# A change to a kernel

A Trainium2 kernel in Tile. Each change is traced through the code before it is run; then its result is given, and at the end why.

## The inputs

From the reference program:

~~~python
D_MODEL = 1024
BATCH = 1
SEQ = 256
DEPTH = 2
MLA_HEADS = 4
MLA_NOPE = 128
MLA_ROPE = 64
MLA_V = 128
MLA_Q_RANK = 384
MLA_KV_RANK = 256
ROPE_THETA = 10000.0
DIFF_HEADS = 4
DIFF_QK = 64
DIFF_V = 2 * DIFF_QK
MIX_WIDTH = MLA_HEADS * MLA_V + DIFF_HEADS * DIFF_V
IN_SIZES = (MLA_Q_RANK, MLA_KV_RANK, MLA_ROPE,
            DIFF_HEADS * 2 * DIFF_QK, DIFF_HEADS * 2 * DIFF_QK, DIFF_HEADS * DIFF_V)
IN_COLS = MLA_Q_RANK + MLA_KV_RANK + MLA_ROPE + 3 * DIFF_HEADS * 2 * DIFF_QK
NUM_BUCKETS = 32
MAX_DISTANCE = 128
D_FF_DENSE = 2816
N_EXPERTS = 8
TOP_K = 2
D_FF_EXPERT = 3584
N_DENSE = (DEPTH + 1) // 2
N_MOE = DEPTH // 2
DN_ALPHA = (2 * DEPTH) ** 0.25
DN_BETA = (8 * DEPTH) ** -0.25
BLOCK_Q = 128
kernel_name = "hybrid_mla_diffattn_deepnorm_moe"
_drawn_inputs = setup_inputs
def setup_inputs(seed: int = 0) -> dict:
    key = jax.random.key(seed)
    ks = jax.random.split(key, 24)
    def nrm(k, shape, scale):
        return jax.random.normal(k, shape, jnp.float32) * scale
    col_scale = jnp.concatenate([jnp.ones((IN_COLS - DIFF_HEADS * DIFF_V,), jnp.float32),
                                 jnp.full((DIFF_HEADS * DIFF_V,), DN_BETA, jnp.float32)])
    return {
        "x": nrm(ks[0], (BATCH, SEQ, D_MODEL), 1.0),
        "rel_bias": nrm(ks[1], (NUM_BUCKETS, DIFF_HEADS), 0.5),
        "w_in": nrm(ks[2], (DEPTH, D_MODEL, IN_COLS), D_MODEL ** -0.5) * col_scale,
        "mla_q_norm": 1.0 + nrm(ks[3], (DEPTH, MLA_Q_RANK), 0.02),
        "mla_kv_norm": 1.0 + nrm(ks[4], (DEPTH, MLA_KV_RANK), 0.02),
        "mla_w_uq": nrm(ks[5], (DEPTH, MLA_Q_RANK, MLA_HEADS * (MLA_NOPE + MLA_ROPE)), MLA_Q_RANK ** -0.5),
        "mla_w_uk": nrm(ks[6], (DEPTH, MLA_KV_RANK, MLA_HEADS * MLA_NOPE), MLA_KV_RANK ** -0.5),
        "mla_w_uv": nrm(ks[7], (DEPTH, MLA_KV_RANK, MLA_HEADS * MLA_V), MLA_KV_RANK ** -0.5 * DN_BETA),
        "diff_lambda": nrm(ks[8], (DEPTH, 4, DIFF_QK), 0.1),
        "diff_norm": 1.0 + nrm(ks[9], (DEPTH, DIFF_V), 0.02),
        "w_o": nrm(ks[10], (DEPTH, MIX_WIDTH, D_MODEL), MIX_WIDTH ** -0.5 * DN_BETA),
        "ln1_g": 1.0 + nrm(ks[11], (DEPTH, D_MODEL), 0.02),
        "ln1_b": nrm(ks[12], (DEPTH, D_MODEL), 0.02),
        "ln2_g": 1.0 + nrm(ks[13], (DEPTH, D_MODEL), 0.02),
        "ln2_b": nrm(ks[14], (DEPTH, D_MODEL), 0.02),
        "ffn_w_gate": nrm(ks[15], (N_DENSE, D_MODEL, D_FF_DENSE), D_MODEL ** -0.5 * DN_BETA),
        "ffn_w_up": nrm(ks[16], (N_DENSE, D_MODEL, D_FF_DENSE), D_MODEL ** -0.5 * DN_BETA),
        "ffn_w_down": nrm(ks[17], (N_DENSE, D_FF_DENSE, D_MODEL), D_FF_DENSE ** -0.5 * DN_BETA),
        "moe_router": nrm(ks[18], (N_MOE, D_MODEL, N_EXPERTS), D_MODEL ** -0.5),
        "moe_w_gate": nrm(ks[19], (N_MOE, N_EXPERTS, D_MODEL, D_FF_EXPERT), D_MODEL ** -0.5 * DN_BETA),
        "moe_w_up": nrm(ks[20], (N_MOE, N_EXPERTS, D_MODEL, D_FF_EXPERT), D_MODEL ** -0.5 * DN_BETA),
        "moe_w_down": nrm(ks[21], (N_MOE, N_EXPERTS, D_FF_EXPERT, D_MODEL), D_FF_EXPERT ** -0.5 * DN_BETA),
    }
def setup_inputs(seed=0):
    import zlib
    import numpy as np
    out = dict(_drawn_inputs(seed))
    spreads = {}
    factors = {'mla_q_norm': 8.0, 'mla_kv_norm': 8.0, 'diff_lambda': 4.604, 'diff_norm': 8.0}
    for name, (base, spread) in spreads.items():
        noise = np.random.default_rng([zlib.crc32(name.encode()), seed]).standard_normal(out[name].shape)
        drawn = base * np.exp(spread * noise) if base else spread * noise
        out[name] = __import__('jax').numpy.asarray(drawn.astype(out[name].dtype))
    for name, factor in factors.items():
        out[name] = (out[name] * factor).astype(out[name].dtype)
    return out
~~~

## The kernel

This version passes the check below. Parts that the changes do not touch are left out, as marked.

~~~python
import math
from contextlib import ExitStack, nullcontext
import numpy as np
import concourse.bass as bass
import concourse.bacc as bacc
import concourse.tile as tile
from concourse import mybir
from concourse.bass_utils import run_bass_kernel_spmd
from concourse.masks import make_identity
F32 = mybir.dt.float32
F32R = mybir.dt.float32r
BF16 = mybir.dt.bfloat16
I32 = mybir.dt.int32
AF = mybir.ActivationFunctionType
ALU = mybir.AluOpType
AX = mybir.AxisListType
PSUM = bass.MemoryType.PSUM
DRAM = bass.MemoryType.DRAM
P = 128
S = 256
D = 1024
KD = D // P
DEPTH = 2
HEADS = 4
NOPE, ROPE = 128, 64
QR, KVR = 384, 256
FF = 2816
E = 8
FE = 3584
RAW, RAW2 = 4, 2
ORDER = [3, 0, 1, 4, 5, 6, 7, 2]
BOUNDS = [32, 64, 96, 128, 160]
NBUCKET = 32
MAXDIST = 128
ALPHA = (2 * DEPTH) ** 0.25
NEG = -1.0e30
C_KV, C_KR, C_DQ, C_DK, C_DV = 384, 640, 704, 1216, 1728
_INS = ['x', 'rel_bias', 'w_in', 'mla_q_norm', 'mla_kv_norm', 'mla_w_uq', 'mla_w_uk', 'mla_w_uv',
# ... lines 39 to 57 left out
def bcast(ap, n=P):
    return bass.AP(tensor=ap.tensor, offset=ap.offset, ap=[[0, n]] + [list(d) for d in ap.ap])
class Route:
    def __init__(self, nc, a, pool, n_experts):
        self.nc, self.pool, self.n = nc, pool, n_experts
        gp, dve = nc.gpsimd, nc.vector
        self.rt = pool.tile([P, KD, E], F32, name="rt")
        self.rt_dram = a['moe_router'][0].rearrange("(k p) e -> p k e", p=P)
        self.iota = pool.tile([P, S], BF16, name="iota")
        gp.iota(self.iota, pattern=[[1, S]], base=0, channel_multiplier=0, allow_small_or_imprecise_dtypes=True)
        self.oh = pool.tile([P, 2, P], F32, name="oh")
    def fetch(self):
        self.nc.gpsimd.dma_start(self.rt, self.rt_dram)
    def logits(self, ps_pool, xT, ident, tmp):
        nc, gp, self.tmp = self.nc, self.nc.gpsimd, tmp
        dve, act, pe = nc.vector, nc.scalar, nc.tensor
        self.tri = tmp.tile([P, 2, P], BF16, name="tri")
# ... lines 75 to 77 left out
        self.low = tmp.tile([P, E, E], F32, name="low")
# ... lines 79 to 81 left out
        rh = tmp.tile([P, KD, E], F32R, name="rth")
        rl = tmp.tile([P, KD, E], F32R, name="rtl")
        act.activation(rh, self.rt, AF.Copy)
        dve.tensor_sub(rl, self.rt, rh.bitcast(F32))
        ps = ps_pool.tile([P, 512], F32, name="tr")
# ... lines 87 to 91 left out
        lt = tmp.tile([E, S], F32, name="lt")
        dve.tensor_copy(lt, ps[:E, :S])
        tp = ps_pool.tile([P, 512], F32, name="tr")
        for t in range(2):
            pe.transpose(tp[:, t * E:(t + 1) * E], lt[:, t * P:(t + 1) * P], ident[:E, :E])
        self.lg = tmp.tile([P, 2, E], F32, name="lg")
        dve.tensor_copy(self.lg.rearrange("p t e -> p (t e)"), tp[:, :2 * E])
    def choose(self):
        pool, dve, lg = self.pool, self.nc.vector, self.lg
        cmp = self.tmp.tile([P, 2, E, E], F32, name="cmp")
        eq = self.tmp.tile([P, 2, E, E], F32, name="eq")
        rank = self.tmp.tile([P, 2, E], F32, name="rank")
        self.maskf = pool.tile([P, 2, E], F32, name="maskf")
        self.maskb = pool.tile([P, 2, E], BF16, name="maskb")
# ... lines 106 to 116 left out
    def places(self, ps_pool):
        nc, pool, tri, maskb, lg = self.nc, self.pool, self.tri, self.maskb, self.lg
        dve, act, pe = nc.vector, nc.scalar, nc.tensor
        ps = ps_pool.tile([P, 512], F32, name="tr")
# ... lines 121 to 125 left out
        self.pos = pool.tile([P, 2, E], F32, name="pos")
        dve.tensor_copy(self.pos.rearrange("p t e -> p (t e)"), ps[:, :2 * E])
        kf = self.tmp.tile([P, E], F32, name="kf")
        self.kind = pool.tile([P, E], I32, name="kind")
# ... lines 130 to 134 left out
        nv = self.tmp.tile([P, 4], F32, name="nv")
        self.gate = gate = pool.tile([P, 2, E], F32, name="gate")
# ... lines 137 to 144 left out
    def kinds(self):
        return [self.nc.values_load(self.kind[0:1, e:e + 1], min_val=0, max_val=len(BOUNDS)) for e in range(self.n)]
def body(ctx, nc, tc, a, out, n_experts=E):
    sync, act, dve, pool, pe = nc.sync, nc.scalar, nc.vector, nc.gpsimd, nc.tensor
    const = ctx.enter_context(tc.tile_pool(name="const", bufs=1))
    raw = ctx.enter_context(tc.tile_pool(name="raw", bufs=RAW))
    dram = ctx.enter_context(tc.tile_pool(name="dram", bufs=1, space=DRAM))
    ident = const.tile([P, P], F32, name="ident")
    make_identity(nc, ident)
    neghalf = const.tile([P, 8], F32, name="neghalf")
    pool.memset(neghalf, -0.5)
    x_sb = const.tile([P, 2, D], F32, name="x_sb")
    def load(ap, src):
        sync.dma_start(ap, src)
        return ap
    def piece(src, parts=1):
        k, n = src.shape[1], src.shape[2]
        t = raw.tile([P, 4096], F32, name="piece")
        v = t[:, :k * n].rearrange("p (a b) -> p a b", b=n)
        for i in range(parts):
            ks = slice(i * k // parts, (i + 1) * k // parts)
            load(v[:, ks], src[:, ks])
        return v
    def rows(ap):
        return ap.rearrange("(k p) f -> p k f", p=P)
    ps_acc = ctx.enter_context(tc.tile_pool(name="ps_acc", bufs=4, space=PSUM))
    ps_mm = ctx.enter_context(tc.tile_pool(name="ps_mm", bufs=2, space=PSUM))
    ps_tr = ctx.enter_context(tc.tile_pool(name="ps_tr", bufs=2, space=PSUM))
    hd = const.tile([P, 2, 512], F32, name="hd")
    route = Route(nc, a, const, n_experts)
    attn = ExitStack()
    units = attn.enter_context(tc.tile_pool(name="units", bufs=1))
    pre = attn.enter_context(tc.tile_pool(name="pre", bufs=1))
    edge = ctx.enter_context(tc.tile_pool(name="edge", bufs=1, side="right"))
    with tc.tile_pool(name="split", bufs=4, side="right") as sp, \
            tc.tile_pool(name="work", bufs=1, side="right") as wk:
        for t in range(2):
            load(x_sb[:, t], a['x'][0, t * P:(t + 1) * P])
        rope = pre.tile([P, 2, 2, 32], F32, name="rope")
        buck = pre.tile([NBUCKET + 1, 2 * S], F32, name="cT0")
        relb = pre.tile([NBUCKET + 1, HEADS], F32, name="relb")
        lamp = pre.tile([P, DEPTH, 4, 64], F32, name="aT1")
        gq = pre.tile([P, DEPTH, 3], F32, name="gq")
        gkv = pre.tile([P, DEPTH, 2], F32, name="gkv")
        gd = pre.tile([P, DEPTH], F32, name="gd")
        bias = pre.tile([P, HEADS, S], F32, name="bias")
        mask = pre.tile([P, S], F32, name="mask")
        neglam = pre.tile([P, DEPTH], F32, name="neglam")
# ... lines 193 to 196 left out
        def small_operands():
            sync.dma_start(relb[:NBUCKET], a['rel_bias'])
            sync.dma_start(buck, a['c_bucket'])
            sync.dma_start(lamp, bcast(a['diff_lambda']))
            sync.dma_start(rope, a['c_rope'].rearrange("(t p) c d -> p t c d", p=P))
            with nc.allow_non_contiguous_dma(reason="a few hundred norm weights"):
                sync.dma_start(gq, a['mla_q_norm'].rearrange("l (k p) -> p l k", p=P))
                sync.dma_start(gkv, a['mla_kv_norm'].rearrange("l (k p) -> p l k", p=P))
                sync.dma_start(gd, a['diff_norm'].rearrange("l p -> p l"))
        def bias_tables():
            tabp = ps_tr.tile([P, 512], F32, name="tr")
            pe.matmul(tabp[:HEADS], relb, buck, start=True, stop=True)
            tab = pre.tile([HEADS, 2 * S], F32, name="cT1")
            dve.tensor_copy(tab, tabp[:HEADS])
            tabd = dram.tile([HEADS, 2 * S], F32, name="tabd")
            pool.dma_start(tabd, tab)
            shifted = pre.tile([P, HEADS, S], F32, name="aT0")
            pool.dma_start(shifted, bass.AP(tensor=tabd.tensor, offset=tabd.offset,
                                            ap=[[1, P], [2 * S, HEADS], [1, S]]))
            return shifted
        def bias_flipped(shifted):
            flip = pre.tile([P, P], F32, name="do")
# ... lines 219 to 221 left out
            for hp in range(2):
                fl = ps_tr.tile([P, 512], F32, name="tr")
# ... lines 224 to 226 left out
            lam = wk.tile([P, DEPTH, 2], F32, name="ss")
            lprod = pre.tile([P, DEPTH * 2, 64], F32, name="ropet")
# ... lines 229 to 238 left out
        def split_into(h, lo, src, after=None):
            hi = act.activation(h, src, AF.Copy)
            with tc.issue_after(after.ins) if after else nullcontext():
                return hi, dve.tensor_sub(lo, src, h.bitcast(F32))
        def split(src, after=None):
            k, n = src.shape[1], src.shape[2]
            h = sp.tile([P, 1024], F32R, name="wh")
            lo = sp.tile([P, 1024], F32R, name="wl")
            hv = h[:, :k * n].rearrange("p (a b) -> p a b", b=n)
            lv = lo[:, :k * n].rearrange("p (a b) -> p a b", b=n)
            split_into(hv, lv, src, after or (norm[-1] if norm else None))
            return hv, lv
        def edge_halves():
            e = edge.tile([P, 2048], F32, name="half")
            return e[:, :D], e[:, D:]
        def early_split(src, parts):
            pair = [p_.rearrange("p (a b) -> p a b", b=src.shape[2]).bitcast(F32R) for p_ in parts]
            split_into(*pair, src)
            return pair
        UNITS = ["qT", "kT", "v", "L0", "L1a", "L1b", "cq", "rk"]
        def unit(name):
            return units.tile([P, 1024], F32, name=name)
        def split_units(srcs):
            out_ = []
            for i, src in enumerate(srcs):
                pair = [unit(UNITS[2 * i + j])[:, :].rearrange("p (a b) -> p a b", b=src.shape[2]).bitcast(F32R)
                        for j in range(2)]
                split_into(*pair, src)
                out_.append(tuple(pair))
            return out_
        def mm3(ps, lt, rt, start, stop):
            pe.matmul(ps, lt[1], rt[0], start=start, stop=False)
            pe.matmul(ps, lt[0], rt[0], start=False, stop=False)
            pe.matmul(ps, lt[0], rt[1], start=False, stop=stop)
        def products(parts):
            for ps, lt, rt, start, stop in parts:
                pe.matmul(ps, lt[0], rt[0], start=start, stop=False)
                pe.matmul(ps, lt[0], rt[1], start=False, stop=False)
            for ps, lt, rt, start, stop in parts:
                pe.matmul(ps, lt[1], rt[0], start=False, stop=stop)
        def at(pair, *idx):
            return tuple(p[idx] for p in pair)
        ALL = slice(None)
        TS = [slice(t * P, (t + 1) * P) for t in range(2)]
        xT = [wk.tile([P, 2, KD, P], F32R, name=n) for n in ("xTh", "xTl")]
        mT = xT
        def to_xT(t, ps_pool=ps_tr, tag="tr"):
            for q in range(2):
                tp = ps_pool.tile([P, 512], F32, name=tag)
                for j in range(4):
                    k = 4 * q + j
                    pe.transpose(tp[:, j * P:(j + 1) * P], x_sb[:, t, k * P:(k + 1) * P], ident)
                last = split_into(*at(xT, ALL, t, slice(4 * q, 4 * q + 4)), tp.rearrange("p (k n) -> p k n", k=4))
            return last
        def power(dst, src, n):
            pool.tensor_tensor(dst, src, neghalf[:, :n], ALU.pow)
        def gain_bias(g, b, l):
            gt, bt = edge_halves()
            pool.dma_start(gt, bcast(a[g][l]))
            pool.dma_start(bt, bcast(a[b][l]))
            return gt, bt
        def layer_norm(t, gb, src):
            st = wk.tile([P, 2, 6], F32, name="st", bufs=2)
# ... lines 302 to 305 left out
            mv = wk.tile([P, 2], F32, name="mv", bufs=2)
            rs = wk.tile([P, 1], F32, name="rs", bufs=2)
# ... lines 308 to 316 left out
        def proj_T(pc, n, evac):
            for m in range(n):
                w = split(pc[:, :, m * P:(m + 1) * P])
                ps = ps_mm.tile([P, 512], F32, name="mm")
                for k in range(KD):
                    mm3(ps[:, :S], at(w, ALL, k), at(xT, ALL, ALL, k), k == 0, k == KD - 1)
                evac(m, ps[:, :S])
        def proj(pc, lT, kt, evac):
            ks, n = pc.shape[1], pc.shape[2]
            pss = [ps_acc.tile([P, 512], F32, name="acc") for _ in range(2)]
            for k0 in range(0, ks, 2):
                kn = min(2, ks - k0)
                w = split(pc[:, k0:k0 + kn])
                for k in range(k0, k0 + kn):
                    for t in range(2):
                        mm3(pss[t][:, :n], at(lT, ALL, t, kt + k), at(w, ALL, k - k0), k == 0, k == ks - 1)
            for t in range(2):
                evac(t, pss[t][:, :n])
        def bank(i):
            return ps_acc.tile([P, 512], F32, name="acc") if i // 2 % 2 else ps_mm.tile([P, 512], F32, name="mm")
        def copy_to(dst):
            return lambda i, ps: act.activation(dst[:, i], ps, AF.Copy)
        def out_proj(pss, lT, w, wk0, k, t, first, last):
            for hf in range(2):
                mm3(pss[t][hf], at(lT, ALL, t, k), at(w, ALL, wk0, slice(hf * 512, (hf + 1) * 512)), first, last)
        def mixer(l, begin):
# ... lines 343 to 348 left out
            pukv = raw.tile([P, 4096], F32, name="piece")
# ... lines 350 to 356 left out
            dv = pre.tile([P, 2, 512], F32, name="dv")
            slabs = [pdv[:, k:k + 2] for k in range(0, KD, 2)]
            ps = [ps_mm.tile([P, 512], F32, name="mm") for _ in range(2)]
            def values(t, k):
                return ps[t], at(xT, ALL, t, k), at(wdv[k // 2], ALL, k % 2), k == 0, k == KD - 1
# ... lines 362 to 378 left out
            cT = [pre.tile([P, 2, 5, P], F32, name=f"cT{j}").bitcast(F32R) for j in range(2)]
            cq = unit("cq")[:, :2 * QR].rearrange("p (t n) -> p t n", t=2)
            ck = pre.tile([P, 2, KVR], F32, name="ck")
            ss = wk.tile([P, 4], F32, name="ss")
# ... lines 383 to 385 left out
            def rotate(dst, src, t, n):
                c = rope[:, t, 0].unsqueeze(1).to_broadcast([P, n, 32])
                s = rope[:, t, 1].unsqueeze(1).to_broadcast([P, n, 32])
                tmp = pre.tile([P, 4, 2, 32], F32, name="ropet")
                sv = src.rearrange("p n (two d) -> p n two d", two=2)
                dv_ = dst.rearrange("p n (two d) -> p n two d", two=2)
                for hf in range(2):
                    dve.tensor_mul(dv_[:, :, hf], sv[:, :, hf], c)
                    dve.tensor_mul(tmp[:, :n, hf], sv[:, :, 1 - hf], s)
                dve.tensor_sub(dv_[:, :, 0], dv_[:, :, 0], tmp[:, :n, 0])
                dve.tensor_add(dv_[:, :, 1], dv_[:, :, 1], tmp[:, :n, 1])
            raw_c = [None] * 4
            def square_sum(i0, dst, n):
                def f(t, ps):
                    raw_c[i0 + t] = ps
                    act.activation(dst[:, t, :n], ps[:, :n], AF.Square, accum_out=ss[:, i0 + t:i0 + t + 1])
                return f
# ... lines 403 to 405 left out
            wuv = early_split(puv, [pre.tile([P, 1024], F32, name=f"aT{j}") for j in range(2)])
# ... lines 407 to 412 left out
            krr = pre.tile([P, 2, 2, 64], F32, name="qr")
            for t in range(2):
                dve.tensor_scalar(cq[:, t], raw_c[t], ss[:, t:t + 1], None, op0=ALU.mult)
                dve.tensor_scalar(ck[:, t, :KVR], raw_c[2 + t][:, :KVR], ss[:, 2 + t:3 + t], None, op0=ALU.mult)
                for j0, n, src, g in ((0, 3, cq, gq), (3, 2, ck, gkv)):
                    tp = ps_tr.tile([P, 512], F32, name="tr")
# ... lines 419 to 427 left out
                tp = ps_tr.tile([P, 512], F32, name="tr")
# ... lines 429 to 433 left out
            def transposed(src, dst, i):
                for kt in range(i + 1):
                    tp = ps_tr.tile([P, 512], F32, name="tr")
                    for h in range(HEADS):
                        pe.transpose(tp[:, h * P:(h + 1) * P], src[:, h, kt * P:(kt + 1) * P], ident)
                    act.activation(dst[kt][:, :, TS[i]], tp.rearrange("p (h n) -> p h n", h=HEADS), AF.Copy)
            def softmax(L):
                nm = wk.tile([P, 4], F32, name="nm", bufs=4)
                sm = wk.tile([P, 4], F32, name="sm", bufs=4)
                dve.tensor_reduce(nm, L, axis=AX.X, op=ALU.max, negate=True)
                for h in range(HEADS):
                    act.activation(L[:, h], L[:, h], AF.Exp, bias=nm[:, h:h + 1], accum_out=sm[:, h:h + 1])
                dve.reciprocal(sm, sm)
                return sm
            def query(h):
                w = split(puq[:, :, h * 192:h * 192 + P])
                ps = bank(h)
                for k in range(3):
                    mm3(ps[:, :S], at(w, ALL, k), at(cT, ALL, ALL, k), k == 0, k == 2)
                act.activation(qnT[:, h], ps[:, :S], AF.Copy)
            diff_L = []
            for i in range(2):
                kn = (i + 1) * P
                off = (1 - i) * P
                if i == 0:
                    L0 = unit("L0").rearrange("p (c h n) -> p c h n", c=2, h=HEADS)
                    L = [L0[:, c] for c in range(2)]
                else:
                    L = [unit(n).rearrange("p (h n) -> p h n", h=HEADS) for n in ("L1a", "L1b")]
# ... lines 463 to 493 left out
            wr = [sp.tile([P, 1024], F32R, name=n)[:, :768].rearrange("p (k h d) -> p k h d", k=3, h=HEADS)
# ... lines 495 to 498 left out
            for t in range(2):
                ps = ps_acc.tile([P, 512], F32, name="acc")
# ... lines 501 to 503 left out
                qr = pre.tile([P, HEADS, 64], F32, name="qr")
                rotate(qr, ps[:, :S].rearrange("p (h d) -> p h d", h=HEADS), t, HEADS)
                tp = ps_tr.tile([P, 512], F32, name="tr")
# ... lines 507 to 516 left out
            for t in range(2):
                ps = ps_acc.tile([P, 512], F32, name="acc")
                for k in range(2):
                    mm3(ps, at(cT, ALL, t, 3 + k), at(wuv, ALL, k), k == 0, k == 1)
                act.activation(v[:, t], ps, AF.Copy)
            aT = [pre.tile([P, HEADS, S], F32, name=f"aT{kt}") for kt in range(2)]
            for i in range(2):
                transposed(diff_L[i][0], aT, i)
                ps = ps_acc.tile([P, 512], F32, name="acc")
                for h in range(HEADS):
                    hs = slice(h * P, (h + 1) * P)
                    for kt in range(i + 1):
                        pe.matmul(ps[:, hs], aT[kt][:, h, TS[i]], dv[:, kt, hs], start=kt == 0, stop=kt == i)
                o = pre.tile([P, HEADS, P], F32, name="do")
                pv = ps.rearrange("p (h d) -> p h d", h=HEADS)
                sq = wk.tile([P, 4], F32, name="sq", bufs=2)
# ... lines 533 to 540 left out
                tp = ps_tr.tile([P, 512], F32, name="tr")
# ... lines 542 to 548 left out
            for i in range(2):
                kn = (i + 1) * P
                off = (1 - i) * P
                L = diff_L[i][1]
                pss = [ps_mm.tile([P, 512], F32, name="mm") for _ in range(2)]
                for hp in range(2):
                    os = [pss[hh][:, hp * S:hp * S + kn] for hh in range(2)]
                    for hh in range(2):
                        h = 2 * hp + hh
                        pe.matmul(os[hh], qnT[:, h, TS[i]], knT[:, h, :kn], start=True, stop=False)
                    for hh in range(2):
                        rs = slice(hh * 64, (hh + 1) * 64)
                        pe.matmul(os[hh], qrT[rs, hp, TS[i]], krT[rs, :kn], start=False, stop=True)
                for hh in range(2):
                    dve.scalar_tensor_tensor(
                        L.rearrange("p (hp hh) n -> p hh hp n", hh=2)[:, hh],
                        pss[hh].rearrange("p (h n) -> p h n", h=2)[:, :, :kn],
                        (NOPE + ROPE) ** -0.5, mask[:, off:off + kn].unsqueeze(1).to_broadcast([P, 2, kn]),
                        op0=ALU.mult, op1=ALU.add)
                sm = softmax(L)
                for h in range(HEADS):
                    dve.tensor_scalar(L[:, h], L[:, h], sm[:, h:h + 1], None, op0=ALU.mult)
                mla_L.append(L)
            gb = gain_bias('ln1_g', 'ln1_b', l)
            pss = [[ps_acc.tile([P, 512], F32, name="acc") for _ in range(2)] for _ in range(2)]
            def latent_values(i):
                ps = ps_mm.tile([P, 512], F32, name="mm")
                for h in range(HEADS):
                    hs = slice(h * P, (h + 1) * P)
                    for kt in range(i + 1):
                        pe.matmul(ps[:, hs], v[:, kt, hs], aT[kt][:, h, TS[i]], start=kt == 0, stop=kt == i)
                split_into(*at(mT, ALL, i, slice(0, 4)), ps.rearrange("p (h n) -> p h n", h=HEADS))
            for k in range(4):
                w = split(pwo[1][:, k:k + 1], first_scaled)
                for t in range(2):
                    out_proj(pss, mT, w, 0, 4 + k, t, k == 0, False)
                if k < 2:
                    transposed(mla_L[k], aT, k)
# ... lines 587 to 589 left out
            for t in range(2):
                for k in range(4):
                    out_proj(pss, mT, w[k], 0, k, t, False, k == 3)
            def finish(t):
                norm.append(layer_norm(t, gb, pss[t]))
                to_xT(t)
            return finish
        def dense_ffn(l, begin):
            gb = gain_bias('ln2_g', 'ln2_b', l)
            wg, wu, wd = rows(a['ffn_w_gate'][0]), rows(a['ffn_w_up'][0]), rows(a['ffn_w_down'][0])
            nf = FF // P
            chunks = [(0, 2)] + [(c0, 4) for c0 in range(2, nf, 4)]
            pss = None
            for c0, cn in chunks:
                cs = slice(c0 * P, (c0 + cn) * P)
                pc = [piece(w[:, :, cs]) for w in (wg, wu)]
                pd = piece(wd[:, c0:c0 + cn])
                hT = [pre.tile([P, 2, 4, P], F32, name=f"aT{j}").bitcast(F32R) for j in range(2)]
                if c0 == 0:
                    w = split_units([p_[:, k:k + 4] for p_ in pc for k in (0, 4)])
                    pst = [[p_.tile([P, 512], F32, name=n) for _ in range(2)] for p_, n in ((ps_mm, "mm"), (ps_acc, "acc"))]
                    for t in range(2):
                        begin(t)
                        ps = pst[t]
                        products([(ps[m][:, :S], at(xT, ALL, t, k), at(w[2 * m + k // 4], ALL, k % 4),
                                   k == 0, k == KD - 1) for m in range(2) for k in range(KD)])
                    for t in range(2):
                        ps = pst[t]
                        sg = wk.tile([P, S], F32, name="sg", bufs=2)
                        act.activation(sg, ps[0][:, :S], AF.Silu)
                        dve.tensor_mul(sg, sg, ps[1][:, :S])
                        tp = ps_tr.tile([P, 512], F32, name="tr")
                        for j in range(2):
                            pe.transpose(tp[:, j * P:(j + 1) * P], sg[:, j * P:(j + 1) * P], ident)
                        split_into(*at(hT, ALL, t, slice(0, 2)), tp[:, :S].rearrange("p (j n) -> p j n", j=2))
                    pss = [[ps_acc.tile([P, 512], F32, name="acc") for _ in range(2)] for _ in range(2)]
                else:
                    for j in range(cn):
                        ps = ps_mm.tile([P, 512], F32, name="mm")
                        for m in range(2):
                            w = split(pc[m][:, :, j * P:(j + 1) * P])
                            for k in range(KD):
                                mm3(ps[:, m * S:(m + 1) * S], at(w, ALL, k), at(xT, ALL, ALL, k), k == 0, k == KD - 1)
                        sg = wk.tile([P, S], F32, name="sg", bufs=2)
                        act.activation(sg, ps[:, :S], AF.Silu)
                        dve.tensor_mul(sg, sg, ps[:, S:])
                        split_into(*at(hT, ALL, ALL, j), sg.rearrange("p (t n) -> p t n", t=2))
                if c0 + cn < nf:
                    for j in range(cn):
                        w = split(pd[:, j:j + 1])
                        for t in range(2):
                            out_proj(pss, hT, w, 0, j, t, c0 + j == 0, False)
                else:
                    w = [split(pd[:, j:j + 1]) for j in range(cn)]
                    for t in range(2):
                        for j in range(cn):
                            out_proj(pss, hT, w[j], 0, j, t, False, j == cn - 1)
            def finish(t):
                norm.append(layer_norm(t, gb, pss[t]))
                to_xT(t)
            return finish
# ... lines 651 to 655 left out
        raw2 = ctx.enter_context(tc.tile_pool(name="raw2", bufs=RAW2))
        gate = ExitStack()
        units = gate.enter_context(tc.tile_pool(name="gate", bufs=1))
        tmp = gate.enter_context(tc.tile_pool(name="route", bufs=1))
        w0 = []
        for n in ('moe_w_gate', 'moe_w_up'):
            w0.append(piece(rows(a[n][0, ORDER[0]])[:, :, :512], 2))
        w0[0] = split_units([w0[0][:, k:k + 2] for k in range(0, KD, 2)])
        begin(0)
        w0[1] = [split(w0[1][:, k:k + 2]) for k in range(0, KD, 2)]
        def first_chunk(t, m):
            products([(ps[t][m], at(xT, ALL, t, k), at(w0[m][k // 2], ALL, k % 2), k == 0, k == KD - 1)
                      for k in range(KD)])
        def first_hidden(t):
            act.activation(hd[:, t], ps[t][0], AF.Silu)
            dve.tensor_mul(hd[:, t], hd[:, t], ps[t][1])
        ps = [[p_.tile([P, 512], F32, name=n) for _ in range(2)] for p_, n in ((ps_mm, "mm"), (ps_acc, "acc"))]
# ... lines 673 to 683 left out
        raw3 = ctx.enter_context(tc.tile_pool(name="raw3", bufs=2))
    moe(ctx, nc, tc, a, out, (raw, raw2, raw3, edge), x_sb, hd, route, ident, neghalf, (ps_acc, ps_mm, ps_tr), n_experts)
def moe(ctx, nc, tc, a, out, raws, x_sb, hd, route, ident, neghalf, psums, n_experts):
    sync, act, dve, pool, pe = nc.sync, nc.scalar, nc.vector, nc.gpsimd, nc.tensor
    ps_acc, ps_mm, ps_tr = psums
    sp = ctx.enter_context(tc.tile_pool(name="msplit", bufs=3))
    mc = ctx.enter_context(tc.tile_pool(name="mconst", bufs=1))
    wk = ctx.enter_context(tc.tile_pool(name="mwork", bufs=1))
    def split_into(h, lo, src):
        act.activation(h, src, AF.Copy)
        dve.tensor_sub(lo, src, h.bitcast(F32))
    acc = mc.tile([P, 2, D], F32, name="acc")
    iota, pos, gate = route.iota, route.pos, route.gate
    HS = [slice(0, 512), slice(512, D)]
    def bank(kind):
        p_, n = {"mm": (ps_mm, "mm"), "acc": (ps_acc, "acc"), "tr": (ps_tr, "tr")}[kind]
        return p_.tile([P, 512], F32, name=n)
    def widths(i):
        return [512, 1024, 1024, 1024] if i == 0 else [1024, 1024, 1024, 512]
    flow = []
    for i in range(n_experts):
        ws = widths(i)
        for c in range(len(ws) + 1):
            for m in range(3):
                cc = c if m < 2 else c - 1
                if 0 <= cc < len(ws) and not (i == 0 and cc == 0 and m < 2):
                    flow += [(i, cc, m, h) for h in range(ws[cc] // 256)]
    place = {u: q for q, u in enumerate(flow)}
    raw, raw2, raw3, edge = raws
    pieces = [pool_.tile([P, 4096], F32, name="piece") for pool_ in (raw, raw, raw2, raw2, raw, raw, raw3, raw3)]
    halves = [p_[:, n * 2048:(n + 1) * 2048] for p_ in pieces for n in range(2)] + [edge.tile([P, 2048], F32, name="half")]
    def view(u):
        i, c, m, h = u
        return halves[place[u] % len(halves)].rearrange("p (a b) -> p a b", b=widths(i)[c] if m < 2 else D)
    def fetch(q):
        if q >= len(flow):
            return
        i, c, m, h = u = flow[q]
        w = a[('moe_w_gate', 'moe_w_up', 'moe_w_down')[m]][0, ORDER[i]].rearrange("(k p) n -> p k n", p=P)
        width, off = widths(i)[c], sum(widths(i)[:c])
        v = view(u)
        k = v.shape[1]
        if m < 2:
            sync.dma_start(v, w[:, h * k:(h + 1) * k, off:off + width])
        elif width == 1024:
            w = a['moe_w_down'][0, ORDER[i]].rearrange("(b p j) n -> p b j n", p=P, j=2)
            sync.dma_start(v, w[:, off // 256 + h])
        else:
            k0 = off // P + h * k
            for p in range(2 if q + 1 == len(flow) else 1):
                n = k // 2 if q + 1 == len(flow) else k
                sync.dma_start(v[:, p * n:(p + 1) * n], w[:, k0 + p * n:k0 + (p + 1) * n])
    def done(u):
        fetch(place[u] + len(halves))
    latest = {}
    def picked(src, oh, j0, kind="tr"):
        tp = bank(kind)
        for j in range(4):
            for t in range(2):
                ins = pe.matmul(tp[:, j * P:(j + 1) * P], src[:, t, (j0 + j) * P:(j0 + j + 1) * P], oh[:, t],
                                  start=t == 0, stop=t == 1)
        latest["pick"] = ins
        return tp
    def four(tp):
        return tp.rearrange("p (k n) -> p k n", k=4)
    def onehot(dst, e, off, weight, n=P):
        for t in range(2):
            dve.tensor_scalar(dst[:, t].rearrange("p (g n) -> p g n", n=n),
                              iota[:, off:off + n].unsqueeze(1).to_broadcast([P, P // n, n]),
                              pos[:, t, e:e + 1], weight[:, t, e:e + 1], op0=ALU.is_equal, op1=ALU.mult)
    def shares(sc, e, off, n=P):
        onehot(oh, e, off, gate, n)
        places_of(sc)
    def places_of(sc):
        tp = bank("tr")
        for t in range(2):
            ins = pe.transpose(tp[:, t * P:(t + 1) * P], oh[:, t], ident)
        latest["sc"] = act.activation(sc, tp[:, :S], AF.Copy)
        return ins
    h_all = hd.rearrange("p a b -> p (a b)")
    def whole(tag, n=1024, pool_=wk):
        return pool_.tile([P, n], F32, name=tag)
    def part(tag, pool_=wk):
        return pool_.tile([P, 1024], F32R, name=tag)
    oh = route.oh
    backs = [mc.tile([P, S], F32, name=f"sc{n}") for n in range(2)]
    def scatter(sc, n, total, last=False):
        for t in range(2):
            for hf in range(2):
                pe.matmul(total[t][hf], sc[:n, t * P:(t + 1) * P], hd[:n, hf], start=False, stop=last)
    def bring(sc, e):
        pss = [[bank(k) for _ in range(2)] for k in ("tr", "acc")]
        for t in range(2):
            for hf in range(2):
                pe.matmul(pss[t][hf], sc[:, t * P:(t + 1) * P], hd[:, hf], start=True, stop=True)
        for t in range(2):
            for hf in range(2):
                o = acc[:, t, HS[hf]]
                dve.scalar_tensor_tensor(o, pss[t][hf], gate[:, t, e:e + 1], o, op0=ALU.mult, op1=ALU.add)
    def split(src):
        h, lo = part("wh", sp), part("wl", sp)
        n = src.shape[-1]
        split_into(h[:, :n], lo[:, :n], src)
        return h, lo
    def mm3(ps, lt, rt, start, stop):
        pe.matmul(ps, lt[1], rt[0], start=start, stop=False)
        pe.matmul(ps, lt[0], rt[0], start=False, stop=False)
        return pe.matmul(ps, lt[0], rt[1], start=False, stop=stop)
    class Part:
        def __init__(self, x, hT0, n, off, parts, kinds, sums):
            self.n, self.off, self.parts, self.kinds = n, off, parts, kinds
            self.g = P // n
            self.y = [bank("acc") for _ in range(sums)]
            self.blocks, self.hT0 = 0, hT0
            if parts:
                self.x, self.h, self.hT = None, h_all, [part("hT"), part("hTl")]
                if hT0 is not None:
                    split_into(*[t[:, :512] for t in self.hT], hT0)
            elif not off:
                self.x, self.h, self.hT = x, h_all, [whole("hT")]
            elif off < P:
                self.x, self.h, self.hT = x, whole("h2", 256), [whole("hT2", 256)]
            else:
                if n == P:
                    self.x, self.h, self.hT = whole("wh", pool_=sp), whole("wl", pool_=sp), [whole("wh", pool_=sp)]
                else:
                    self.x, self.h, self.hT = whole("x2", 256), whole("h2", 256), [whole("hT2", 256)]
        def tokens(self, k):
            if self.parts:
                return [t[:, k * P:(k + 1) * P] for t in self.x]
            if self.off == P:
                c0 = k * P if self.n == P else k % 2 * P + k // 2 * self.n
                return self.x[:, c0:c0 + self.n]
            return self.x[:, k * P + self.off:k * P + self.off + self.n]
        def products(self, m, v, k0):
            w = v.shape[2] // self.g
# ... lines 820 to 822 left out
            for k in range(k0, k0 + v.shape[1]):
                at = dict(start=k == 0, stop=k == KD - 1)
                if self.parts and k < 4 and self.x is None:
                    for j, ps in enumerate(self.ps):
                        pe.matmul(ps, xg[:, k * P:(k + 1) * P], v[:, k - k0, j * 512:(j + 1) * 512], **at)
                    continue
                if self.parts:
                    if self.x is None:
                        self.x = [part("xgh"), part("xgl")]
# ... lines 832 to 834 left out
                    for j, ps in enumerate(self.ps):
                        mm3(ps, self.tokens(k), [x[:, j * 512:(j + 1) * 512] for x in s], **at)
                    continue
                for j, ps in enumerate(self.ps):
                    for g in range(self.g):
                        pe.matmul(ps[g * self.n:(g + 1) * self.n, :b], self.tokens(k),
                                  v[:, k - k0, g * w + j * b:g * w + (j + 1) * b], **at)
        def active(self, m, width):
            w = width // self.g
            for j, ps in enumerate(self.ps):
                b = min(w, 512)
                h = self.h[:, j * 512:j * 512 + b]
                if m == 0:
                    act.activation(h, ps[:, :b], AF.Silu)
                else:
                    dve.tensor_mul(h, h, ps[:, :b])
        def into_hT(self, j0, tp):
            n = tp.shape[-1]
            if self.parts:
                split_into(*[x[:, j0:j0 + n] for x in self.hT], tp)
            else:
                act.activation(self.hT[0][:, j0:j0 + n], tp, AF.Copy)
        def turned(self, width):
            self.blocks = width // self.g // P
            for j0 in range(0, self.blocks, 4):
                tp, nb = bank("tr"), min(4, self.blocks - j0)
                for j in range(j0, j0 + nb):
                    b = j // 2 * 256 + j % 2
                    cols = slice(b, b + 255, 2) if width == 1024 else slice(j * P, (j + 1) * P)
                    pe.transpose(tp[:, (j - j0) * P:(j - j0 + 1) * P], self.h[:, cols], ident)
                self.into_hT(j0 * P, tp[:, :nb * P])
        def hidden(self, j):
            if self.blocks:
                c0 = j % self.blocks * P + j // self.blocks * self.n
            elif self.off == P:
                c0 = j * self.n
            elif not self.parts:
                return self.hT0[:, j * P + self.off:j * P + self.off + self.n]
            else:
                c0 = j * P
            x = [t[:, c0:c0 + self.n] for t in self.hT]
            return x if self.parts else x[0]
        def down(self, v, j0, first, last, cut=512):
            w = min(D // self.g, 512)
            for j in range(2):
                at = dict(start=first and j0 + j == 0, stop=last and j == 1)
                if self.parts:
                    s = split(v[:, j])
                    for hf in range(2):
                        latest["down"] = mm3(self.y[hf], self.hidden(j0 + j), [x[:, HS[hf]] for x in s], **at)
                    continue
                for i in range(D // w):
                    y, g, c = self.result(i)
                    for q in range(0, w, cut):
                        b = min(w, cut)
                        latest["down"] = pe.matmul(y[g * self.n:(g + 1) * self.n, c + q:c + q + b], self.hidden(j0 + j),
                                                   v[:, j, i * w + q:i * w + q + b], **at)
        def result(self, i):
            g = i % self.g
            return (self.y[i], 0, 0) if self.n == P else (self.y[g % len(self.y)], g, 0)
        def end(self):
            r0 = self.off % P
            to = hd.rearrange("p a b -> p (a b)")
            w = min(D // self.g, 512)
            for i in range(D // w):
                y, g, c = self.result(i)
                x = act if (i + bool(r0)) % 2 else dve
                copy = act.copy if x is act else dve.tensor_copy
                ins = copy(to[r0:r0 + self.n, i * w:(i + 1) * w], y[g * self.n:(g + 1) * self.n, c:c + w])
                if x is dve:
                    latest["end"] = ins
    A, ACC, TR = "mm", "acc", "tr"
    CLASSES = [[(32, 0, False, (A, A), 2)],
               [(64, 0, False, (A, A), 2)],
               [(64, 0, False, (A, A), 1), (32, 64, False, (ACC, ACC), 1)],
               [(P, 0, True, (A, ACC), 2)],
               [(P, 0, True, (A, A), 2), (32, P, False, (ACC, ACC), 1)],
               [(P, 0, True, (A, A), 2), (P, P, False, (TR, TR), 2)]]
    def pick(q, kind="tr"):
        (act.copy if q else dve.tensor_copy)(xg[:, q * 512:(q + 1) * 512], picked(x_sb, oh, 4 * q, kind))
    def pick_few(src, w, tmp, to):
        n = 32
        tp = bank("tr")
        for t in range(2):
            for g in range(4):
                pe.matmul(tp[g * n:(g + 1) * n, :w], oh[:, t, :n], src[:, t, g * w:(g + 1) * w],
                          start=t == 0, stop=t == 1)
        act.copy(tmp[:, :w], tp[:, :w])
        tp = bank("tr")
        for c in range(0, w, P):
            pe.transpose(tp[:, c:c + P], tmp[:, c:c + P], ident)
        act.copy(to, tp[:, :w])
    def scatter_few(sc, y):
        n = 32
        pss = [bank(k) for k in ("mm", "mm", "tr", "tr")]
        for t in range(2):
            for g, ps in enumerate(pss):
                gs = slice(g * n, (g + 1) * n)
                pe.matmul(ps[:, t * S:(t + 1) * S], sc[gs, t * P:(t + 1) * P], y[gs], start=True, stop=True)
        for g, ps in enumerate(pss):
            o = acc[:, :, g * S:(g + 1) * S]
            dve.tensor_add(o, o, ps.rearrange("p (t n) -> p t n", t=2))
    def bring_weighted(sc, n):
        for t in range(2):
            for hf in range(2):
                ps, o = bank("tr"), acc[:, t, HS[hf]]
                pe.matmul(ps, sc[:n, t * P:(t + 1) * P], hd[:n, hf], start=True, stop=True)
                dve.tensor_add(o, o, ps)
    def expert(i, cls, hT0, mine, sc2):
        e, ws = ORDER[i], widths(i)
        final = i + 1 == n_experts
        parts = [Part(xg, hT0, *p_) for p_ in CLASSES[cls]]
        beyond = [p_ for p_ in parts if p_.off == P]
        few = bool(beyond) and beyond[0].n < P
        def pick_beyond(p_):
            onehot(oh, e, P, route.maskf)
            if few:
                pick_few(x_sb, 256, p_.h, p_.x)
                if i == 0:
                    pick_few(hd, P, p_.h, p_.hT[0][:, :P])
                return
            for src, j0, to in ((x_sb, 0, p_.x[:, :512]), (x_sb, 4, p_.x[:, 512:]), (hd, 0, p_.hT[0][:, :512])):
                if src is x_sb or i == 0:
                    act.activation(to, picked(src, oh, j0), AF.Copy)
        to_pick = beyond[:]
        at_once = cls == 5
        step, turn = len(parts), parts[:]
        def by_turns(units, f):
            for u0 in range(0, len(units), step):
                for p_ in turn:
                    if p_ in to_pick:
                        to_pick.remove(p_)
                        pick_beyond(p_)
                    for u in units[u0:u0 + step]:
                        f(p_, u)
                turn.reverse()
                for u in units[u0:u0 + step]:
                    done(u)
        def down(c):
            n = ws[c] // 256
            cut = 256 if cls == 1 and c == 1 else 512
            by_turns([(i, c, 2, h) for h in range(n)], lambda p_, u: p_.down(
                view(u), 2 * u[3], c == 0, c + 1 == len(ws) and u[3] + 1 == n, cut))
        for c, width in enumerate(ws):
            if i == 0 and c == 0:
                continue
            for m in range(2):
                by_turns([(i, c, m, h) for h in range(width // 256)], lambda p_, u: p_.products(
                    m, view(u), u[3] * (KD * 256 // width)))
                if m == 0 and c > (i == 0) and not at_once:
                    for p_ in parts:
                        p_.turned(ws[c - 1])
                for p_ in turn[::-1]:
                    p_.active(m, width)
            if c:
                down(c - 1)
            if at_once and c + 1 < len(ws):
                for p_ in parts:
                    p_.turned(width)
        for p_ in parts:
            p_.turned(ws[-1])
        if i == 0:
            for t in range(2):
                act.activation(acc[:, t], x_sb[:, t], AF.Copy, scale=ALPHA)
        if beyond:
            shares(sc2, e, P, beyond[0].n)
        if not final:
            onehot(oh, ORDER[i + 1], 0, route.maskf)
        total = None
        if final:
            shares(mine, e, 0)
            total = [[bank(k) for hf in range(2)] for k in ("mm", "tr" if beyond else "acc")]
            for t in range(2):
                for hf in range(2):
                    pe.matmul(total[t][hf], ident, acc[:, t, HS[hf]], start=True, stop=False)
            free = halves[place[i, 2, 2, 0] % len(halves)]
            gb = [free[:, m * D:(m + 1) * D] for m in range(2)]
            for v, n in zip(gb, ('ln2_g', 'ln2_b')):
                sync.dma_start(v, bcast(a[n][1]))
        turn[:] = parts[::-1]
        down(len(ws) - 1)
        for p_ in beyond:
            if few and not final:
                act.copy(p_.h, p_.y[0][:, :S])
                scatter_few(sc2, p_.h)
            else:
                p_.end()
                if final:
                    scatter(sc2, p_.n, total)
                else:
                    bring_weighted(sc2, p_.n)
        used = sum(p_.n for p_ in parts if p_.off < P)
        for r0, r1 in ((32, 64), (64, P), (96, P)):
            if r0 >= used and not (r0 == 96 and used <= 64):
                pool.memset(hd[r0:r1], 0.0)
        for p_ in parts:
            if p_.off < P:
                p_.end()
        if final:
            scatter(mine, P, total, True)
            last_norm(total, gb)
            return
        with tc.issue_after(latest["down"].ins):
            turned = places_of(sc2)
        ahead(i + 1, (pe, turned), (act, latest["sc"]), (dve, latest["end"]))
    def last_norm(z, gb):
        o = out.rearrange("o (t p) d -> p (o t) d", p=P)
        sums = wk.tile([P, 8], F32, name="sums")
        for t in range(2):
            mv = wk.tile([P, 2], F32, name=f"mv{t}")
            rs = wk.tile([P, 1], F32, name=f"rs{t}")
            if t == 0:
                st = wk.tile([P, 2, 6], F32, name="st")
                for hf in range(2):
                    dve.bn_stats(st[:, hf], z[t][hf])
                dve.bn_aggr(mv, st)
                dve.tensor_scalar(mv[:, 1:2], mv[:, 1:2], 1e-5, None, op0=ALU.add)
            else:
                for hf in range(2):
                    act.activation(hd[:, hf], z[t][hf], AF.Copy, scale=-1.0 / (32 * D), accum_out=sums[:, hf:hf + 1])
                act.activation(sums[:, 2:3], sums[:, 0:1], AF.Identity, bias=sums[:, 1:2])
                act.activation(mv[:, 0:1], sums[:, 2:3], AF.Copy, scale=-32.0)
                for hf in range(2):
                    act.activation(hd[:, hf], z[t][hf], AF.Square, scale=1.0 / 32, bias=sums[:, 2:3],
                                   accum_out=sums[:, 4 + hf:5 + hf])
                pool.tensor_tensor(mv[:, 1:2], sums[:, 4:5], sums[:, 5:6], ALU.add)
                pool.tensor_scalar(mv[:, 1:2], mv[:, 1:2], 1e-5, None, op0=ALU.add)
            pool.tensor_tensor(rs, mv[:, 1:2], neghalf[:, :1], ALU.pow)
            for hf in range(2):
                v = acc[:, t, HS[hf]]
                dve.scalar_tensor_tensor(v, z[t][hf], mv[:, 0:1], gb[0][:, HS[hf]], op0=ALU.subtract, op1=ALU.mult)
                dve.scalar_tensor_tensor(v, v, rs, gb[1][:, HS[hf]], op0=ALU.mult, op1=ALU.add)
                sync.dma_start(o[:, t, HS[hf]], v)
    for q in range(len(halves)):
        fetch(q)
    kinds = route.kinds()
    xg = mc.tile([P, 1024], F32, name="xg")
    def ahead(i, *behind):
        for x, ins in behind:
            with tc.issue_after(ins.ins):
                tc.switch_hint({x.engine: kinds[ORDER[i]]}, len(CLASSES), f"expert{i}")
    for i, e in enumerate(ORDER):
        hT0 = None
# ... lines 1078 to 1084 left out
        else:
            for q in range(2):
                pick(q, "mm")
            bring(backs[(i - 1) % 2], ORDER[i - 1])
        for cls in tc.Switch(kinds[e], len(CLASSES), f"expert{i}"):
            expert(i, cls, hT0, backs[i % 2], backs[(i + 1) % 2])
def kernel(**inputs):
    nc = bacc.Bacc("TRN2", target_bir_lowering=False, num_devices=1)
    arrays, aps = {}, {}
    given = {name: np.ascontiguousarray(inputs[name]) for name in _INS}
    for name, v in {**given, **constants()}.items():
        arrays[f"in_{name}_dram"] = v
        aps[name] = nc.dram_tensor(f"in_{name}_dram", v.shape, mybir.dt.from_np(v.dtype), kind="ExternalInput").ap()
    out = nc.dram_tensor("out_0_dram", (1, S, D), F32, kind="ExternalOutput").ap()
    with tile.TileContext(nc) as tc, ExitStack() as ctx:
        body(ctx, nc, tc, aps, out)
    r = run_bass_kernel_spmd(nc, [arrays], core_ids=[0])
    return r.results[0]["out_0_dram"]
~~~

## The check

Each version is built for the chip and then run in the instruction-level simulator with its race detector on. The run must end, and the outputs must be finite and agree with the reference within bounds. A version can fail by a data race, a semaphore race, a deadlock, NaN or inf, wrong values, a read of memory that it has not written, or a refusal by the build. The simulator fills memory that was never written with NaN and refuses most reads of bytes that still belong to an earlier tile. Tile gives a tile its slot at its first write; tiles of one tag take their slots in the order in which the code first writes them, while other ready work may be reordered; a deadlock over slots is found when the kernel is built.

## Change 1, to the kernel above

~~~diff
--- before.py
+++ after.py
@@ -880,8 +880,9 @@
                 at = dict(start=first and j0 + j == 0, stop=last and j == 1)
                 if self.parts:
                     s = split(v[:, j])
-                    for hf in range(2):
-                        latest["down"] = mm3(self.y[hf], self.hidden(j0 + j), [x[:, HS[hf]] for x in s], **at)
+                    for q in range(0, D, cut):
+                        latest["down"] = mm3(self.y[q // 512][:, q % 512:q % 512 + cut], self.hidden(j0 + j),
+                                             [x[:, q:q + cut] for x in s], **at)
                     continue
                 for i in range(D // w):
                     y, g, c = self.result(i)
@@ -944,6 +945,9 @@
         e, ws = ORDER[i], widths(i)
         final = i + 1 == n_experts
         parts = [Part(xg, hT0, *p_) for p_ in CLASSES[cls]]
+        grouped = final and parts[0].n == 32
+        if grouped:
+            parts[0].y = parts[0].y[:1]
         beyond = [p_ for p_ in parts if p_.off == P]
         few = bool(beyond) and beyond[0].n < P
         def pick_beyond(p_):
@@ -972,9 +976,9 @@
                     done(u)
         def down(c):
             n = ws[c] // 256
-            cut = 256 if cls == 1 and c == 1 else 512
+            cut = 256 if c == 1 and cls in ((1, 3, 5) if i else (1, 4)) else 512
             by_turns([(i, c, 2, h) for h in range(n)], lambda p_, u: p_.down(
-                view(u), 2 * u[3], c == 0, c + 1 == len(ws) and u[3] + 1 == n, cut))
+                view(u), 2 * u[3], c == 0, c + 1 == len(ws) and u[3] + 1 == n, 512 if p_.off else cut))
         for c, width in enumerate(ws):
             if i == 0 and c == 0:
                 continue
@@ -1002,7 +1006,7 @@
             onehot(oh, ORDER[i + 1], 0, route.maskf)
         total = None
         if final:
-            shares(mine, e, 0)
+            shares(mine, e, 0, 32 if grouped else P)
             total = [[bank(k) for hf in range(2)] for k in ("mm", "tr" if beyond else "acc")]
             for t in range(2):
                 for hf in range(2):
@@ -1023,6 +1027,24 @@
                     scatter(sc2, p_.n, total)
                 else:
                     bring_weighted(sc2, p_.n)
+        if grouped:
+            y = whole("h2", 256)
+            dve.tensor_copy(y[:, :P], parts[0].y[0][:, :P])
+            act.copy(y[:, P:], parts[0].y[0][:, P:S])
+            for r in range(2):
+                for t in range(2):
+                    for hf in range(2):
+                        g = 2 * hf + (r + t) % 2
+                        gs = slice(g * 32, (g + 1) * 32)
+                        ins = pe.matmul(total[t][hf][:, g % 2 * S:(g % 2 + 1) * S], mine[gs, t * P:(t + 1) * P], y[gs],
+                                        start=False, stop=r == 1)
+                        if r:
+                            tc.add_manual_dep(ins.ins, fence.ins.name, mybir.DependencyInfo(
+                                mybir.DependencyClass.Sync, mybir.DependencyReason.DATA), reason="groups of rows")
+                if not r:
+                    fence = dve.memset(mine[gs, t * P:t * P + 1], 0.0)
+            last_norm(total, gb)
+            return
         used = sum(p_.n for p_ in parts if p_.off < P)
         for r0, r1 in ((32, 64), (64, P), (96, P)):
             if r0 >= used and not (r0 == 96 and used <= 64):
~~~

### Trace

1. The hunks in order.
 - `Part.down`, parts branch: the loop over `hf` becomes `for q in range(0, D, cut)`. It touches the `y` banks (tag "acc") and the column slices of the split tiles.
 - `expert`: `grouped = final and parts[0].n == 32`, with `parts[0].y` cut to one bank.
 - `down(c)`: a new `cut` rule, and 512 is passed when `p_.off` is nonzero.
 - `shares(mine, e, 0, 32 if grouped else P)`: the layout of `oh` and of `mine` (`backs[1]`, since i = 7).
 - New tail: `y = whole("h2", 256)`, two copies out of PSUM, eight matmuls into `total`, a `dve.memset` in `mine`, manual dependencies, `last_norm`, and return.

2. Parts branch with cut = 512: q = 0 and 512 give `y[0][:, 0:512]` and `y[1][:, 0:512]` with x columns 0:512 and 512:1024. That equals the old `HS` slices.
 With cut = 256, q = 0, 256, 512, 768 give banks 0, 0, 1, 1 at columns 0, 256, 0, 256. Each operand pair has 256 columns, and all 1024 are covered once.

3. Can a start flag in the second half of a bank clear the bits of the first half? The Trainium skill's PSUM page says that a starting matmul clears a whole bank on the quadrants it writes, so start at both q = 0 and q = 256 would lose a partial sum.
 The flag is `start=first and j0 + j == 0`, with `first` being `c == 0` of `down(c)`. The cut is 256 only under `c == 1`, so start is False there. At c = 1 of four chunks `c + 1 == len(ws)` is also False, so stop is False. The sums begun at c = 0 continue column by column.

4. Which classes see the new cut? For i > 0 these are 1, 3 and 5; for i = 0 they are 1 and 4.
 Class 1 has n = 64, g = 2, w = 512, and splits into 256 as before. Class 3 has one part, offset 0. Classes 4 and 5 have a second part with off = 128, which gets 512 and so its old widths. Only loop granularity changes.

5. Grouped runs at i = 7 with class 0 only, since other classes begin with n = 64 or 128. Its single part has g = 4.
 In `down`, w = min(256, 512) = 256, and i = 0..3 call `result(i)`: `self.y[g % len(self.y)]` with length 1 gives `y[0]`. Outputs go to rows 0:32, 32:64, 64:96, 96:128, columns 0:256.
 Do four starts in one bank destroy one another? Each writes a different 32-partition quadrant, and the zero region is bank × written quadrants. The groups are independent, and they are column tiles with K = 128, which may share a bank on disjoint partitions.
 The second "acc" tile is never written, so it takes no slot. Acc demand is one bank of sums plus two for `total[1]`, under four; the "mm" pair is wanted by `total[0]` after the last `active` has read it, as before.

6. `shares(mine, 7th, 0, 32)`: `onehot` repeats `iota[:, 0:32]` over four groups of 32 columns, so `oh[token, t, 32g + n]` is the gate where pos equals n. The transpose and copy put it in `mine[32g + n, t*128 + token]`. Every quadrant holds the same 32 places, and class 0 has a 32-place part only. All 128 rows and 256 columns of `mine` are written by `act.activation(sc, tp[:, :S], ...)`.

7. `y` copies: columns 0:128 by VectorE and 128:256 by ScalarE, all 128 rows, every one written by step 5. Do the two engines collide on the bank? Tile serializes two engines on one bank within a tensor. Both halves are written before the matmuls read `y[gs]`. Tag "h2" is already a [P, 256] tag of this pool, and class 0 has no other live "h2".
 Row 32g + n of `y` is place n, output columns 256g to 256g + 255.

8. The eight matmuls, by g = 2·hf + (r + t) % 2:
 - r = 0: (t0,hf0) g0, (t0,hf1) g2, (t1,hf0) g1, (t1,hf1) g3.
 - r = 1: (t0,hf0) g1, (t0,hf1) g3, (t1,hf0) g0, (t1,hf1) g2.
 
 Each bank `total[t][hf]` receives both of its groups at columns (g % 2)·256, so global column 256g is right. Shapes are lhsT [32, 128], rhs [32, 256], out [128, 256], with matching start partitions. The `ident` matmul opened all 512 columns with start, so start=False adds to ALPHA·x and the earlier experts.

9. Do different row tiles write one bank at once? The PSUM page forbids that, and it raises a collision or gives wrong sums. Within r = 0 the four matmuls use four distinct banks, and within r = 1 likewise. Only r = 0 against r = 1 meets: `total[0][0]` takes g0 and then g1.
 The fence is `dve.memset(mine[gs, t * P:t * P + 1], 0.0)` with the loop's last values g = 3, t = 1: rows 96:128, column 128. The last r = 0 matmul reads `mine[96:128, 128:256]`, so the memset must wait for it through the tracked write-after-read. The TensorE page states that matmuls complete in program order, so the three before it are done too.
 Each r = 1 matmul carries a Sync edge to `fence`; from is the matmul and to is the fence, the same sense as the edges of `issue_after`, from the later instruction to the earlier. `fence` is bound at the end of r = 0, before use.
 The `ident` matmuls precede the last `down` in the code, and the `y` copies wait on the `down` products, so they finish before row tile work begins, under code order.

10. Does the memset damage a value still needed? Rows 96:128 of t = 1 are read only at r = 0. In r = 1, t = 1 uses g0 and g2, and g3 is used with t = 0, columns 0:128. Column 128 is not read again, and `mine` has no later reader in the last expert.
 Could the scheduler put the g1 matmul of t1 behind the g3 one, leaving it outside the fence? All four depend on the same copies and `mine`, with their `ident` matmuls earlier on the queue, so traced order is the natural one. The possibility is small but not excluded by a printed line.

11. The early return skips the `hd` memsets, `end()`, and `scatter(mine, P, total, True)`. The old scatter read `hd`; the new tail reads `y` instead. `last_norm` writes `hd[:, hf]` before anything reads it there, and its `gb` DMA is unchanged. `ahead`, with its use of `latest["end"]`, was already unreachable when final. All `total` banks get stop=True at r = 1 before the normalization reads them. The lines left out of `products` do not decide this.

12. The riskiest new access is the second row group adding into a bank of `total`. It is closed by the memset's dependence on the last r = 0 read of `mine` together with the manual Sync edge. The split start flags are closed by `c == 1`. Remaining doubt lies in the reordering of step 10 and in the builder's handling of the manual edge. The forecast is a pass.

Verdict before the run: it passes the check (chance of passing: 83 in 100).

### Result

The version passed the check. It also gave the right result on a Trainium2 chip.

## Why change 1 passed

A near version failed with a data race:

~~~text
PsumBankConflict: PSUM bank conflict (core 0): PE WRITE(mm_41933) and the earlier PE WRITE(mm_41933) both use PSUM bank 4, partitions 0-31, and nothing orders them: the earlier instruction is PE instruction #6705 and engine PE is only synchronized with PE instructions through #6704. PSUM collision: two Tensor Engine matmuls from different row tiles (stationary operands at SBUF partitions 0 and 32, tiling mode 32x128) write the same PSUM bank quadrant (partitions 0-127 and 0-127) without ordering. The PE array runs different row tiles of one tiling mode concurrently; on trn2 this is NRT error 1004 (PSUM_COLLISION) at 4 or more fp32 columns per matmul and silently wrong sums at 1-2 columns.
[cut]
~~~

From that version to this one:

~~~diff
--- before.py
+++ after.py
@@ -1032,5 +1032,4 @@
             dve.tensor_copy(y[:, :P], parts[0].y[0][:, :P])
             act.copy(y[:, P:], parts[0].y[0][:, P:S])
-            first = {}
             for r in range(2):
                 for t in range(2):
@@ -1041,7 +1040,8 @@
                                         start=False, stop=r == 1)
                         if r:
-                            tc.add_manual_dep(ins.ins, first[t, hf].ins.name, mybir.DependencyInfo(
+                            tc.add_manual_dep(ins.ins, fence.ins.name, mybir.DependencyInfo(
                                 mybir.DependencyClass.Sync, mybir.DependencyReason.DATA), reason="groups of rows")
-                        first[t, hf] = ins
+                if not r:
+                    fence = dve.memset(mine[gs, t * P:t * P + 1], 0.0)
             last_norm(total, gb)
             return
~~~

The place most likely to break is the grouped tail. Each bank `total[t][hf]` receives one row group at r = 0 and another at r = 1: `total[0][0]` takes rows 0:32 of `mine` and `y`, then rows 32:64. These are different row tiles writing the same bank and partitions. The rule is on the Trainium skill's PSUM page and in the message: different row tiles of one tiling mode must not write one bank quadrant unordered, and queue order on the tensor engine does not order them.

The near version tied each second matmul to `first[t, hf]`, another PE instruction. Its message reports row tiles at partitions 0 and 32, with PE synchronized only through #6704 while the earlier writer is #6705. The manual edge between two PE instructions therefore yielded no sufficient wait; why the builder dropped or weakened it is not printed.

The passing version routes the order through another engine: `fence = dve.memset(mine[gs, t * P:t * P + 1], 0.0)`. With g = 3, t = 1 it overwrites a column that the last r = 0 matmul reads, so it must wait for that matmul, and each r = 1 matmul waits for `fence`. Matmuls complete in program order, so that one wait covers all four. The zeroed column, `mine[96:128, 128]`, is not read again, because r = 1 reads group 3 only with t = 0.

The trace in hindsight. The forecast was right, and step 9 decided it: it found the collision of row tiles and the VectorE fence that orders them. Steps 3 and 5 rightly close the start flags, by `c == 1` and by separate quadrants. The run settles the doubt of step 10 about the order of the r = 0 matmuls and the closing doubt about the manual edge, for the program as built. Steps 9 and 10 rested partly on an assumed order ("under code order", "the natural one"), and step 9 on a reading of which argument of the manual edge waits; the near version shows that such an edge between two PE instructions was not enough. Step 11 set aside the left-out lines of `products` without resting on them.

To carry over. When matmuls from different row tiles of one tiling mode accumulate into one PSUM bank quadrant, check that a wait or an explicit drain orders the second after completion of the first, as here through another engine's instruction that depends on it; a manual edge between the two PE instructions did not suffice here.
